# A change to a kernel

A Trainium2 kernel in Tile. Each change is traced through the code before it is run; then its result is given, and at the end why.

## The inputs

From the reference program:

~~~python
D_MODEL = 1024
BATCH = 1
SEQ = 512
DEPTH = 1
CHUNK = 64
EPS = 1e-6
HG_HEADS = 4
HG_DK = 128
HG_DV = 128
HG_WIDTH = HG_HEADS * HG_DK
HG_VWIDTH = HG_HEADS * HG_DV
DN_HEADS = 4
DN_DK = 128
DN_DV = 128
DN_KW = DN_HEADS * DN_DK
DN_VW = DN_HEADS * DN_DV
CONV_W = 4
D_FF = -(-8 * D_MODEL // (3 * 256)) * 256
IN_SIZES = (HG_WIDTH, HG_WIDTH, HG_VWIDTH, HG_VWIDTH,
            DN_KW, DN_KW, DN_VW,
            DN_VW, DN_HEADS, DN_HEADS,
            D_MODEL, D_MODEL)
IN_WIDTH = sum(IN_SIZES)
IN_SPLITS = tuple(int(s) for s in np.cumsum(IN_SIZES)[:-1])
kernel_name = "hgrn2_gdn_parallel_hybrid"
_drawn_inputs = setup_inputs
def setup_inputs(seed: int = 0) -> dict:
    key = jax.random.key(seed)
    ks = jax.random.split(key, 20)
    f32 = jnp.float32
    def nrm(k, shape, scale):
        return jax.random.normal(k, shape, f32) * scale
    def gain(k, n):
        return 1.0 + 0.02 * jax.random.normal(k, (DEPTH, n), f32)
    dt = jnp.exp(jax.random.uniform(ks[6], (DEPTH, DN_HEADS), f32, np.log(1e-3), np.log(1e-1)))
    return {
        "x": jax.random.normal(ks[0], (BATCH, SEQ, D_MODEL), f32),
        "hg_lower_bounds": nrm(ks[1], (DEPTH, HG_WIDTH), 0.1),
        "pre_mix_w": gain(ks[2], D_MODEL),
        "w_in": nrm(ks[3], (DEPTH, D_MODEL, IN_WIDTH), D_MODEL ** -0.5),
        "hg_norm_w": gain(ks[4], HG_DV),
        "conv_w": nrm(ks[5], (DEPTH, CONV_W, 2 * DN_KW + DN_VW), CONV_W ** -0.5),
        "dn_a_log": jnp.log(jax.random.uniform(ks[7], (DEPTH, DN_HEADS), f32, 1.0, 16.0)),
        "dn_dt_bias": dt + jnp.log(-jnp.expm1(-dt)),
        "dn_norm_w": gain(ks[8], DN_DV),
        "w_o_hg": nrm(ks[9], (DEPTH, HG_VWIDTH, D_MODEL), HG_VWIDTH ** -0.5),
        "w_o_dn": nrm(ks[10], (DEPTH, DN_VW, D_MODEL), DN_VW ** -0.5),
        "w_out": nrm(ks[11], (DEPTH, D_MODEL, D_MODEL), D_MODEL ** -0.5),
        "post_mix_w": gain(ks[12], D_MODEL),
        "pre_ffn_w": gain(ks[13], D_MODEL),
        "w_gate_up": nrm(ks[14], (DEPTH, D_MODEL, 2 * D_FF), D_MODEL ** -0.5),
        "w_down": nrm(ks[15], (DEPTH, D_FF, D_MODEL), D_FF ** -0.5),
        "post_ffn_w": gain(ks[16], D_MODEL),
    }
def setup_inputs(seed=0):
    import zlib
    import numpy as np
    out = dict(_drawn_inputs(seed))
    spreads = {}
    factors = {'hg_norm_w': 4.676,
     'dn_norm_w': 4.992,
     'post_mix_w': 3.503,
     'pre_ffn_w': 3.299,
     'post_ffn_w': 4.946}
    for name, (base, spread) in spreads.items():
        noise = np.random.default_rng([zlib.crc32(name.encode()), seed]).standard_normal(out[name].shape)
        drawn = base * np.exp(spread * noise) if base else spread * noise
        out[name] = __import__('jax').numpy.asarray(drawn.astype(out[name].dtype))
    for name, factor in factors.items():
        out[name] = (out[name] * factor).astype(out[name].dtype)
    return out
~~~

## The kernel

This version passes the check below. Parts that the changes do not touch are left out, as marked.

~~~python
import math
from contextlib import ExitStack, nullcontext
import numpy as np
import concourse.bass as bass
import concourse.tile as tile
from concourse import mybir
F32 = mybir.dt.float32
F32R = mybir.dt.float32r
BF16 = mybir.dt.bfloat16
U32 = mybir.dt.uint32
AF = mybir.ActivationFunctionType
ALU = mybir.AluOpType
P = 128
S = 512
D = 1024
KD = D // P
NC_ = S // P
NH = 4
DFF = 2816
NF = DFF // P
EPS = 1e-6
NEG = -30000.0
HG_LEVELS = (64, 32, 16, 8, 4, 2, 1)
HG_MASKS = (16, 8, 4, 2, 1)
OFF = dict(hg_q=0, hg_f=512, hg_i=1024, hg_g=1536, dn_q=2048, dn_k=2560, dn_v=3072,
           dn_g=3584, dn_ab=4096, m_a=4104, m_b=5128)
ORDER = ["dn_k", "dn_q", "hg_f", "dn_v", "hg_q", "dn_g", "hg_g", "m_b0", "m_b1", "m_a0", "m_a1"]
def _cols(name):
    if name in ("m_a0", "m_b0"):
        return OFF[name[:3]]
    if name in ("m_a1", "m_b1"):
        return OFF[name[:3]] + 512
    return OFF[name]
class K:
    def __init__(self, ctx, nc, tc, I, out):
        self.nc, self.tc, self.I, self.out = nc, tc, I, out
        e = ctx.enter_context
        self.cp = e(tc.tile_pool(name="cp", bufs=1))
        self.wp = e(tc.tile_pool(name="wp", bufs=1))
        self.bp = e(tc.tile_pool(name="bp", bufs=1))
        self.tp = e(tc.tile_pool(name="tp", bufs=1))
        self.dp = e(tc.tile_pool(name="dp", bufs=1, space=bass.MemoryType.DRAM))
        self.ps = e(tc.tile_pool(name="ps", bufs=1, space=bass.MemoryType.PSUM))
        self.n = self.ncol = self.nraw = 0
        self.log = {}
    def name(self, s):
        self.n += 1
        return f"{s}_{self.n}"
    def slot(self, i, shape, dt=F32):
        return self.bp.tile(shape, dt, tag=f"s{i}", name=self.name(f"s{i}"), bufs=1)
    def dct(self, shape=(P, NH, P), dt=F32):
        return self.tp.tile(list(shape), dt, tag="dct", name=self.name("dct"), bufs=9)
    def hct(self, shape=(P, NH, P), dt=F32):
        return self.tp.tile(list(shape), dt, tag="hct", name=self.name("hct"), bufs=7)
    def st(self):
        return self.tp.tile([P, NH, P], F32, tag="st", name=self.name("st"), bufs=3)
    def sm(self, shape, bufs=1):
        nm = self.name("sm")
        return self.cp.tile(shape, F32, tag=nm, name=nm, bufs=1)
    def col(self):
        if self.ncol % 16 == 0:
            self.cols = self.sm([P, 16])
        self.ncol += 1
        return self.cols[:, (self.ncol - 1) % 16:(self.ncol - 1) % 16 + 1]
    def bank(self, tag, bufs, shape):
        return self.ps.tile(list(shape), F32, tag=tag, name=self.name(tag), bufs=bufs)
    def mm_ps(self, shape=(P, 512)):
        return self.bank("mm", 3, shape)
    def dps(self, shape=(P, NH, P)):
        return self.bank("dps", 3, shape)
    def hps(self, shape=(P, NH, P)):
        return self.bank("hps", 2, shape)
    def wload(self, src, shape):
        nc = self.nc
        n = shape[1] * shape[2]
        with self.tc.high_priority():
            raw = self.wp.tile([P, 1040], F32, tag="raw", name=self.name("raw"), bufs=2)
            hi = self.wp.tile([P, 1040], F32R, tag="whi", name=self.name("whi"), bufs=3)
            lo = self.wp.tile([P, 1040], F32R, tag="wlo", name=self.name("wlo"), bufs=3)
            nc.sync.dma_start(out=raw[:, :n], in_=src)
            nc.scalar.copy(hi[:, :n], raw[:, :n])
            nc.vector.tensor_tensor(out=lo[:, :n], in0=raw[:, :n], in1=hi[:, :n].bitcast(F32),
                                    op=ALU.subtract)
        r = lambda t: t[:, :n].rearrange("p (a b) -> p a b", a=shape[1])
        return r(hi), r(lo)
    def mm3(self, ps, lh, ll, rh, rl, start, stop):
        mm = self.nc.tensor.matmul
        return [mm(ps, lh, rh, start=start, stop=False), mm(ps, lh, rl, start=False, stop=False),
                mm(ps, ll, rh, start=False, stop=stop)]
    def split(self, hi, lo, src, eng=None):
        self.nc.scalar.copy(hi, src)
        self.tt(lo, src, hi.bitcast(F32), ALU.subtract, eng)
    def dense_in(self, name, evac, x=None, fts=range(4)):
        xh, xl = x or (self.xhi, self.xlo)
        for ft in fts:
            wh, wl = self.wload(self.I["w_in_a"][ORDER.index(name) * 4 + ft], (P, KD, P))
            ps = self.mm_ps()
            for k in range(KD):
                for m in self.mm3(ps, wh[:, k, :], wl[:, k, :], xh[k // 4][:, k % 4, :], xl[k // 4][:, k % 4, :],
                                  k == 0, k == KD - 1):
                    self.log.setdefault(name, []).append(m)
            with self.tc.high_priority():
                evac(ft, ps)
        return m
    def sigmoid(self, out, in_, tmp=None):
        a = self.nc.scalar.activation
        t = tmp if tmp is not None else out
        a(t, in_, AF.Exp, scale=-1.0)
        a(t, t, AF.Ln, bias=self.one)
        a(out, t, AF.Exp, scale=-1.0)
    def tt(self, out, a, b, op, eng=None):
        (eng or self.nc.vector).tensor_tensor(out=out, in0=a, in1=b, op=op)
    def stt(self, out, a, s, b, op0, op1):
        self.nc.vector.scalar_tensor_tensor(out=out, in0=a, scalar=s, in1=b, op0=op0, op1=op1)
    def consts(self):
        nc, I = self.nc, self.I
        nc.scalar.preload_act_table_set("natural_log_exp_and_others")
        self.onesr = self.cp.tile([P, P], F32R, name="onesr")
        self.first = nc.vector.memset(self.onesr.bitcast(F32), 1.0)
        self.one = self.cp.tile([P, 1], F32, name="one")
        nc.vector.memset(self.one, 1.0)
        self.eps = self.cp.tile([P, 1], F32, name="eps")
        nc.vector.memset(self.eps, EPS)
        self.lnqs = self.cp.tile([P, 1], F32, name="lnqs")
        nc.vector.memset(self.lnqs, -0.5 * math.log(128.0))
        self.pmw = self.cp.tile([P, KD], F32, name="pmw")
        nc.gpsimd.dma_start(out=self.pmw, in_=I["pre_mix_w"])
        ncm = 3 + len(HG_MASKS)
        self.cm = self.cp.tile([P, ncm, P], F32, name="cm")
        self.ident, self.triu, self.negm = (self.cm[:, i, :] for i in range(3))
        self.hgm = {h: self.cm[:, 3 + i, :] for i, h in enumerate(HG_MASKS)}
        self.cw = self.cp.tile([P, 12, 4], F32, name="cw")
        self.hnw = self.cp.tile([P, 1], F32, name="hnw")
        self.dnw = self.cp.tile([P, 1], F32, name="dnw")
        self.albc = self.cp.tile([P, 2, 4], F32, name="albc")
        self.lbraw = self.cp.tile([P, 4], F32, name="lbraw")
    def load_consts(self):
        nc, I = self.nc, self.I
        nc.sync.dma_start(out=self.cm[:, 1:], in_=I["cmat"][:, 1:])
        nc.gpsimd.dma_start(out=self.cw, in_=I["conv_w"])
        nc.gpsimd.dma_start(out=self.hnw, in_=I["hg_norm_w"])
        nc.gpsimd.dma_start(out=self.dnw, in_=I["dn_norm_w"])
        nc.gpsimd.dma_start(out=self.lbraw, in_=I["hg_lower_bounds"])
        nc.gpsimd.dma_start(out=self.albc[:, 0, :], in_=I["dn_a_log"].partition_broadcast(P))
        nc.gpsimd.dma_start(out=self.albc[:, 1, :], in_=I["dn_dt_bias"].partition_broadcast(P))
    def start(self):
        nc, I = self.nc, self.I
        V, A = nc.vector, nc.scalar
# ... lines 149 to 156 left out
        for k in range(KD):
# ... lines 158 to 160 left out
            if k % 2 == 0:
                raw, hi, lo = (self.wp.tile([P, 1040], F32 if t == "raw" else F32R, tag=t, name=self.name(t), bufs=n)
# ... lines 163 to 182 left out
        A.activation(self.rstd, self.ssq, AF.Ln, scale=1.0 / D, bias=self.eps)
        A.activation(self.rstd, self.rstd, AF.Exp, scale=-0.5)
# ... lines 185 to 213 left out
    def normalise(self):
        self.xhi = [self.slot(i, [P, 4, S], F32R) for i in range(2)]
        self.xlo = [self.slot(2 + i, [P, 4, S], F32R) for i in range(2)]
        for k in range(KD):
            g, j = k // 4, k % 4
            x, h, pw = self.xr[g][:, j, :], self.xhi[g][:, j, :], self.pmw[:, k:k + 1]
            self.tt(x, x, self.rbc, ALU.mult, self.nc.gpsimd)
            self.nc.scalar.activation(h, x, AF.Copy, scale=pw)
            self.stt(self.xlo[g][:, j, :], x, pw, h.bitcast(F32), ALU.mult, ALU.subtract)
    def small_hg(self):
        nc = self.nc
        V, A = nc.vector, nc.scalar
# ... lines 226 to 242 left out
        A.activation(self.ln1m, lb, AF.Ln, scale=-1.0, bias=self.one)
        self.tt(self.dAB, self.ln1m, self.lnlb, ALU.subtract)
    def gates(self):
        nc = self.nc
        V, A = nc.vector, nc.scalar
# ... lines 248 to 254 left out
        A.activation(e, e, AF.Ln, bias=self.one)
# ... lines 256 to 264 left out
        A.activation(ea, ea, AF.Ln, bias=self.one)
# ... lines 266 to 270 left out
        self.tt(self.Gm, self.Gm, lnb.rearrange("p c h -> p (c h)"), ALU.subtract)
        gp = self.dps((16, P))
        nc.tensor.matmul(gp, g, self.triu, start=True, stop=True)
        gs = self.sm([16, P])
        A.copy(gs, gp)
        gd = self.dp.tile([16 * P], F32, name="gd")
        nc.gpsimd.dma_start(out=gd.rearrange("(a b) -> a b", a=16), in_=gs)
        self.gb = self.slot(8, [P, NC_, NH, P])
        self.gdma = nc.gpsimd.dma_start(out=self.gb.rearrange("p c h t -> p (c h t)"), in_=gd.partition_broadcast(P))
    def gates_late(self):
        V, A = self.nc.vector, self.nc.scalar
        self.gl = self.sm([P, NC_, 4])
        V.tensor_copy(self.gl, self.gb[:, :, :, P - 1])
        self.egl = self.sm([P, NC_, 4])
        A.activation(self.egl, self.gl, AF.Exp)
        self.kdw = self.sm([P, NC_, 4])
        self.tt(self.kdw, self.gl, self.Gm.rearrange("p (c h) -> p c h", c=NC_), ALU.subtract)
        A.activation(self.kdw, self.kdw, AF.Exp)
    def conv_evac(self, y, base, scale=None):
        def f(h, ps):
            if scale is not None:
                t = self.dct((P, 512))
                self.tt(t, ps, scale, ALU.mult)
                ps = t
            w = lambda j: self.cw[:, base + h, j:j + 1]
            self.nc.scalar.activation(y[:, h, :], ps, AF.Copy, scale=w(3))
            for s in (1, 2, 3):
                self.stt(y[:, h, s:], ps[:, :S - s], w(3 - s), y[:, h, s:], ALU.mult, ALU.add)
        return f
    def silu(self, y):
        for h in range(0, NH, 2):
            t = self.dct((P, 512)), self.dct((P, 512))
            for i in range(2):
                self.sigmoid(t[i], y[:, h + i, :])
                self.tt(y[:, h + i, :], y[:, h + i, :], t[i], ALU.mult)
    def colsum(self, sq, ct, ps, n=512, after=None):
        hi, lo = ct((P, n), F32R), ct((P, n), F32R)
        self.split(hi, lo, sq)
        ps = ps((P, n))
        with self.tc.issue_after(after.ins) if after else nullcontext():
            self.nc.tensor.matmul(ps, self.onesr, hi, start=True, stop=False)
            self.nc.tensor.matmul(ps, self.onesr, lo, start=False, stop=True)
        return ps
    def l2(self, y, qscale, after):
        nc = self.nc
        A = nc.scalar
        for h in range(NH):
            t = self.dct((P, 512))
            A.activation(t, y[:, h, :], AF.Square)
            ps = self.colsum(t, self.dct, self.dps, after=after[h])
            A.activation(t, ps, AF.Ln, bias=self.eps)
            if qscale:
                A.activation(t, t, AF.Exp, scale=-0.5, bias=self.lnqs)
            else:
                A.activation(t, t, AF.Exp, scale=-0.5)
            self.tt(y[:, h, :], y[:, h, :], t, ALU.mult)
    def dn_scratch(self):
        nc = self.nc
        z = self.dct((P, P))
        with self.tc.issue_after(self.gdma.ins):
            nc.gpsimd.memset(z, 0.0)
        t3 = [self.dp.tile([NC_ * NH, P + 1, P], F32, name=f"scr{i}") for i in range(3)]
        self.full = [t[:, :P, :].rearrange("h j i -> j h i") for t in t3]
        self.blk = lambda i, d, m, n, s=1: bass.AP(t3[i].tensor, t3[i].offset + d,
                                                   [[32 * P + 32, 4 * NC_ * NH], [s * P, m], [1, n]])
        nc.gpsimd.dma_start(out=self.full[2], in_=z.unsqueeze(1).to_broadcast([P, NC_ * NH, P]))
    def dn_decay(self, c):
        lm = self.dct()
        gmb = self.Gm[:, c * 4:c * 4 + 4].unsqueeze(2).to_broadcast([P, NH, P])
        self.tt(lm, self.gb[:, c], gmb, ALU.subtract)
        self.stt(lm, lm, 0.0, self.negm.unsqueeze(1).to_broadcast([P, NH, P]), ALU.min, ALU.add)
        self.nc.scalar.activation(lm, lm, AF.Exp)
        return lm
    def dn_early(self):
        nc = self.nc
        self.B = self.slot(9, [P, NC_, NH, P])
        self.U = self.slot(10, [P, NC_, NH, P])
        w = self.slot(15, [P, 2048])
        Bb = w[:, :1024].rearrange("p (i j) -> p i j", i=32)
        for c in range(NC_):
            self.dn_kk(c)
            if c % 2:
                hs = slice(c * NH - NH, c * NH + NH)
                nc.gpsimd.dma_start(out=self.full[0][:, hs], in_=self.B[:, c - 1:c + 1].rearrange("p c h t -> p (c h) t"))
        for i in range(2):
            nc.gpsimd.dma_start(out=Bb[i * 64:i * 64 + 64], in_=self.blk(0, 0, 32, 32))
        with self.tc.high_priority():
            self.dn_sub(Bb, w[:, 1024:1536].rearrange("p (i j) -> p i j", i=32), w[:, 1536:])
    def dn_kk(self, c):
        nc = self.nc
        cs = slice(c * P, c * P + P)
        lm = self.dn_decay(c)
        ps = self.dps()
        for h in range(NH):
            nc.tensor.matmul(ps[:, h, :], self.kT[:, h, cs], self.kT[:, h, cs], start=True, stop=True)
        self.tt(self.B[:, c], ps, lm, ALU.mult)
    def dn_sub(self, Bb, R, tmp):
        nc = self.nc
        V = nc.vector
        with self.tc.issue_after(self.first.ins):
            V.memset(R, 0.0)
        for i in range(2):
# ... lines 373 to 385 left out
    def dn_inv(self, between):
        nc = self.nc
        A, T = nc.scalar, nc.tensor
        CS = range(NC_)
        B, U = ([x[:, c] for c in CS] for x in (self.B, self.U))
        T0 = self.slot(14, [P, NC_, NH, P])
        Tm = [T0[:, c] for c in CS]
        between = iter(between)
        now = self.tc.high_priority
        def products(*lst):
            with now(), self.tc.issue_after(next(between).ins):
                for o, l, r in lst:
                    T.matmul(o, l, r, start=True, stop=True)
        halves = [(slice(i, i + 32), slice(i + 32, i + 64)) for i in (0, 64)]
        for L, _ in halves:
            nc.gpsimd.dma_start(out=T0[L, :, :, L].rearrange("p c h t -> p (c h) t"), in_=self.full[1][L, :, L])
        for c in (0, 2):
            hs = slice(c * NH, c * NH + 2 * NH)
            nc.gpsimd.dma_start(out=self.U[:, c:c + 2].rearrange("p c h t -> p (c h) t"), in_=self.full[2][:, hs])
        P1 = []
        for c in CS:
            ps = self.dps()
            P1.append(self.dct())
            for L, H in halves:
                products(*((ps[H, h, :32], B[c][L, h, H], Tm[c][L, h, L]) for h in range(NH)))
                with now():
                    A.copy(P1[c][H, :, :32].rearrange("p h (q e) -> p h e q", e=2),
                           ps[H, :, :32].rearrange("p h (e q) -> p h e q", e=2))
        for c in CS:
            ps = self.dps()
            for L, H in halves:
                products(*((ps[L, h, :32], P1[c][H, h, :32], U[c][H, h, H]) for h in range(NH)))
                with now():
                    A.mul(U[c][L, :, H], ps[L, :, :32], -1.0)
        for c in CS:
            ps = self.dps()
            with now(), self.tc.issue_after(next(between).ins):
                for h in range(NH):
                    T.transpose(ps[:64, h, :64], U[c][:64, h, :64], self.ident[:64, :64])
            Tm[c] = self.dct()
            with now():
                A.copy(Tm[c][:64, :, :64], ps[:64, :, :64])
        H = slice(64, P)
        L = slice(0, 64)
        P1 = []
        for c in CS:
            ps = self.dps()
            products(*((ps[H, h, L], B[c][L, h, H], Tm[c][L, h, L]) for h in range(NH)))
            P1.append(self.dct())
            with now():
                A.copy(P1[c][H, :, L], ps[H, :, L])
        for c in CS:
            ps = self.dps()
            products(*((ps[L, h, L], P1[c][H, h, L], U[c][H, h, H]) for h in range(NH)))
            with now():
                A.mul(U[c][L, :, H], ps[L, :, L], -1.0)
    def dn_prep(self, c):
        nc = self.nc
        A, T = nc.scalar, nc.tensor
        cs = slice(c * P, c * P + P)
        lm = self.dn_decay(c)
        ps = self.dps()
        for h in range(NH):
            T.matmul(ps[:, h, :], self.kT[:, h, cs], self.qT[:, h, cs], start=True, stop=True)
        self.tt(self.B[:, c], ps, lm, ALU.mult)
        ps = self.dps()
        for h in range(NH):
            T.transpose(ps[:, h, :], self.kT[:, h, cs], self.ident)
        eg = self.gb[:, c]
        A.activation(eg, eg, AF.Exp)
        self.stt(self.kT[:, :, cs], self.kT[:, :, cs], -1.0, eg, ALU.mult, ALU.mult)
        self.tt(self.qT[:, :, cs], self.qT[:, :, cs], eg, ALU.mult)
        self.tt(self.gb[:, c], ps, self.kdw[:, c, :].unsqueeze(2).to_broadcast([P, NH, P]), ALU.mult)
    def dn_step(self, c):
        nc = self.nc
        V, A, T = nc.vector, nc.scalar, nc.tensor
        cs = slice(c * P, c * P + P)
        ps = self.dps()
# ... lines 464 to 468 left out
        Y = self.dct()
        A.copy(Y, ps)
        ps = self.dps()
# ... lines 472 to 481 left out
        if c < NC_ - 1:
# ... lines 483 to 486 left out
            if c:
                for h in range(NH):
                    self.stt(Sn[:, h, :], self.Sd[:, h, :], self.egl[:, c, h:h + 1], ps[:, h, :],
                             ALU.mult, ALU.add)
            else:
                V.tensor_copy(Sn, ps)
            self.Sd = Sn
        return self.head_norm(c, o, self.gdn, self.odn, self.dct, self.dps)
    def head_norm(self, c, o, gate, dst, ct, ps):
        nc = self.nc
        A = nc.scalar
        cs = slice(c * P, c * P + P)
        r = ct((P, 512))
        A.activation(r, o.rearrange("p h t -> p (h t)"), AF.Square)
        og = ct()
        self.tt(og, o, gate[:, :, cs], ALU.mult)
        yield
        sp = self.colsum(r, ct, ps)
        A.activation(r, sp, AF.Ln, scale=1.0 / P, bias=self.eps)
        A.activation(r, r, AF.Exp, scale=-0.5)
        self.tt(og, og, r.rearrange("p (h t) -> p h t", h=NH), ALU.mult)
        hi, lo = dst
        self.split(hi[:, :, cs], lo[:, :, cs], og)
    def hg_prep(self):
        nc = self.nc
        V, A = nc.vector, nc.scalar
        f = self.hf
        self.hk = self.slot(13, [P, NC_, NH, P])
        for c in range(NC_):
            fc, kc = f[:, c], self.hk[:, c]
            e = self.hct()
            A.activation(e, fc, AF.Abs)
            A.activation(e, e, AF.Exp, scale=-1.0)
            A.activation(e, e, AF.Ln, bias=self.one)
            self.stt(kc, fc, 0.0, e, ALU.max, ALU.add)
            self.stt(fc, fc, 0.0, e, ALU.min, ALU.subtract)
            z = self.hct()
            for h in range(NH):
                A.activation(kc[:, h, :], kc[:, h, :], AF.Exp, scale=-1.0, bias=self.ln1m[:, h:h + 1])
                A.activation(z[:, h, :], fc[:, h, :], AF.Abs, bias=self.dAB[:, h:h + 1])
                V.tensor_scalar(out=fc[:, h, :], in0=fc[:, h, :], scalar1=self.ln1m[:, h:h + 1],
                                scalar2=self.lnlb[:, h:h + 1], op0=ALU.add, op1=ALU.max)
            A.activation(z, z, AF.Exp, scale=-1.0)
            A.activation(z, z, AF.Ln, bias=self.one)
            self.tt(z, z, fc, ALU.add)
            for h in range(NH):
                V.tensor_tensor_scan(out=fc[:, h, :], data0=self.onesr.bitcast(F32), data1=z[:, h, :], initial=0.0,
                                     op0=ALU.mult, op1=ALU.add)
    def hg_attn(self, c, out):
        nc = self.nc
        V, A, T = nc.vector, nc.scalar, nc.tensor
        b, k, q = self.hf[:, c], self.hk[:, c], self.hq[:, c]
        AT = self.hct()
        out.append(AT)
        pr = self.hct()
        self.tt(pr, k, q, ALU.mult, nc.gpsimd)
        ps = self.colsum(pr.rearrange("p h t -> p (h t)"), self.hct, self.hps)
        self.tt(AT, ps.rearrange("p (h t) -> p h t", h=NH), self.ident.unsqueeze(1).to_broadcast([P, NH, P]), ALU.mult)
        v = lambda x: x.rearrange("p h (n two) -> p h n two", two=2)
        bv, qv, kv, av = v(b), v(q), v(k), v(AT)
        E = self.hct((P, NH, 64))
        self.tt(E, bv[:, :, :, 1], bv[:, :, :, 0], ALU.subtract, nc.gpsimd)
        A.activation(E, E, AF.Exp)
        self.tt(E, E, qv[:, :, :, 1], ALU.mult)
        self.tt(E, E, kv[:, :, :, 0], ALU.mult)
        ps = self.colsum(E.rearrange("p h n -> p (h n)"), self.hct, self.hps, 256)
        V.copy_predicated(av[:, :, :, 1], self.hgm[1].rearrange("p (n two) -> p n two", two=2)[:, :, 1].bitcast(U32)
                          .unsqueeze(1).to_broadcast([P, NH, 64]), ps.rearrange("p (h n) -> p h n", h=NH))
        yield
        for lev in HG_LEVELS[:-1]:
            v = lambda x: x.rearrange("p h (n two t) -> p (h n) two t", two=2, t=lev)
            n = NH * P // (2 * lev)
            E = self.hct()
            Ev, bv, qv, kv = v(E), v(b), v(q), v(k)
            ref = bv[:, :, 0, lev - 1:lev].to_broadcast([P, n, lev])
            self.tt(Ev[:, :, 1, :], bv[:, :, 1, :], ref, ALU.subtract, nc.gpsimd)
            self.tt(Ev[:, :, 0, :], ref, bv[:, :, 0, :], ALU.subtract, nc.gpsimd)
            A.activation(E, E, AF.Exp)
            self.tt(Ev[:, :, 1, :], Ev[:, :, 1, :], qv[:, :, 1, :], ALU.mult)
            self.tt(Ev[:, :, 0, :], Ev[:, :, 0, :], kv[:, :, 0, :], ALU.mult)
            ps = self.hps()
            if lev >= 32:
                for i in range(0, P, 2 * lev):
                    for h in range(NH):
                        T.matmul(ps[i:i + lev, h, :lev], E[:, h, i:i + lev], E[:, h, i + lev:i + 2 * lev],
                                 start=True, stop=True)
                    A.copy(AT[i:i + lev, :, i + lev:i + 2 * lev], ps[i:i + lev, :, :lev])
                yield
                continue
            for h in range(NH):
                T.matmul(ps[:, h, :], E[:, h, :], E[:, h, :], start=True, stop=True)
            V.copy_predicated(AT, self.hgm[lev].bitcast(U32).unsqueeze(1).to_broadcast([P, NH, P]), ps)
            yield
    def hg_step(self, c, AT):
        nc = self.nc
        V, A, T = nc.vector, nc.scalar, nc.tensor
        b, k, q = self.hf[:, c], self.hk[:, c], self.hq[:, c]
        vv = lambda h: self.vhg[:, c, h * P:h * P + P]
        o = self.hps()
        for h in range(NH):
            T.matmul(o[:, h, :], vv(h), AT[:, h, :], start=(h == 0), stop=(c == 0), skip_group_check=True)
        if c < NC_ - 1:
            kd = self.hct()
            self.tt(kd, b[:, :, P - 1:P].to_broadcast([P, NH, P]), b, ALU.subtract, nc.gpsimd)
            A.activation(kd, kd, AF.Exp)
            self.tt(kd, kd, k, ALU.mult)
            ps = self.hps()
            for h in range(NH):
                T.transpose(ps[:, h, :], kd[:, h, :], self.ident)
            kt = self.hct()
            A.copy(kt, ps)
            ps = self.hps()
            for h in range(NH):
                T.matmul(ps[:, h, :], kt[:, h, :], vv(h), start=True, stop=True)
        A.activation(b, b, AF.Exp)
        if c:
            self.tt(q, q, b, ALU.mult)
            for h in range(NH):
                T.matmul(o[:, h, :], self.Sh[:, h, :], q[:, h, :], start=False, stop=True, skip_group_check=True)
        if c < NC_ - 1:
            Sn = self.st()
            if c:
                for h in range(NH):
                    self.stt(Sn[:, h, :], self.Sh[:, h, :], b[:, h, P - 1:P], ps[:, h, :],
                             ALU.mult, ALU.add)
            else:
                V.tensor_copy(Sn, ps)
            self.Sh = Sn
        return self.head_norm(c, o, self.ghg, self.ohg, self.hct, self.hps)
    def gate_evac(self, g, w):
        def f(h, ps):
            t = g[:, h, :]
            self.sigmoid(t, ps)
            self.stt(t, ps, w, t, ALU.mult, ALU.mult)
        return f
    def mixers(self):
        nc = self.nc
        V, A = nc.vector, nc.scalar
        cm = lambda t: (lambda h, ps: A.copy(t[:, :, h, :], ps.rearrange("p (c t) -> p c t", c=NC_)))
        run = lambda g: [None for _ in g]
        self.kT = self.slot(11, [P, NH, S])
        self.dense_in("dn_k", self.conv_evac(self.kT, 4, self.rbc), self.u)
        self.normalise()
        with self.tc.issue_after(self.lasta.ins), self.tc.issue_after(self.lastv.ins):
            self.gates()
            self.small_hg()
        self.dn_scratch()
        self.silu(self.kT)
        self.hf = self.slot(6, [P, NC_, NH, P])
        self.dense_in("hg_f", cm(self.hf), fts=range(2))
        self.l2(self.kT, False, [self.log["hg_f"][i] for i in (30, 34, 38, 42)])
        self.dn_early()
        self.dense_in("hg_f", cm(self.hf), fts=range(2, 4))
        self.gates_late()
        self.qT = self.slot(12, [P, NH, S])
        self.dense_in("dn_q", self.conv_evac(self.qT, 0))
        self.silu(self.qT)
        self.vT = self.slot(7, [P, NH, S])
        self.dense_in("dn_v", self.conv_evac(self.vT, 8))
        self.l2(self.qT, True, [self.log["dn_v"][i] for i in (38, 50, 62, 74)])
        self.gdn = self.slot(5, [P, NH, S])
        self.dense_in("dn_g", self.gate_evac(self.gdn, self.dnw))
        early, eg = {}, {}
        def qe(i, ps):
            early[i] = self.hct((P, 512))
            A.copy(early[i], ps)
        def gge(i, ps):
            eg[i] = self.hct((P, 512))
            self.sigmoid(eg[i], ps)
            self.stt(eg[i], ps, self.hnw, eg[i], ALU.mult, ALU.mult)
        self.hg_prep()
        self.silu(self.vT)
        self.dense_in("hg_q", qe)
        self.dense_in("hg_g", gge, fts=range(2))
        self.dn_inv((self.log["hg_q"] + self.log["hg_g"])[43::3])
        for c in range(NC_):
            self.dn_prep(c)
        self.odn = [self.slot(14 + i, [P, NH, S], F32R) for i in range(2)]
        prev = None
        for c in range(NC_):
            n = self.dn_step(c)
            next(n)
            if prev:
                run(prev)
            prev = n
        run(prev)
        early_b = self.dp.tile([4, P, S], F32, name="early_b")
        def gate_out(ft, ps):
            t = self.hct((P, 512))
            self.sigmoid(t, ps)
            nc.gpsimd.dma_start(out=early_b[ft], in_=t)
        self.dense_in("m_b0", gate_out)
        self.hq = self.slot(11, [P, NC_, NH, P])
        self.ghg = self.slot(12, [P, NH, S])
        for i in range(4):
            nc.gpsimd.tensor_copy(self.hq[:, :, i, :], early[i].rearrange("p (c t) -> p c t", c=NC_))
        for i in range(2):
            nc.gpsimd.tensor_copy(self.ghg[:, i, :], eg[i])
        at = []
        run(self.hg_attn(0, at))
        self.dense_in("hg_g", self.gate_evac(self.ghg, self.hnw), fts=range(2, 4))
        self.ohg = [self.slot(7 + i, [P, NH, S], F32R) for i in range(2)]
        for c in range(NC_):
            nxt = self.hg_attn(c + 1, at) if c + 1 < NC_ else iter(())
            for _ in range(3):
                next(nxt, None)
            n = self.hg_step(c, at[c])
            next(n)
            run(nxt)
            run(n)
        self.mb = [self.slot(9 + i, [P, NH, S]) for i in range(2)]
        nc.gpsimd.dma_start(out=self.mb[0], in_=early_b.rearrange("f p t -> p f t"))
        def y_dn(ft, ps):
            y = self.mb[ft // 4][:, ft % 4, :]
            if ft < 4:
                self.tt(y, ps, y, ALU.mult)
            else:
                A.copy(y, ps)
        self.y_proj(0, self.odn, y_dn)
        def gate_b(ft, ps):
            self.sigmoid(ps, ps)
            y = self.mb[1][:, ft, :]
            self.tt(y, ps, y, ALU.mult)
        self.dense_in("m_b1", gate_b)
        self.ma = [self.slot((6, 13)[i], [P, NH, S]) for i in range(2)]
        for i in range(2):
            self.dense_in(f"m_a{i}", lambda ft, ps: self.sigmoid(self.ma[i][:, ft, :], ps))
    def y_proj(self, m, o, evac):
        for ch in range(4):
            wh, wl = self.wload(self.I["w_o"][m, ch], (P, 4, 256))
            for f2 in range(2):
                sl = slice(f2 * P, f2 * P + P)
                ps = self.mm_ps()
                for k in range(4):
                    self.mm3(ps, wh[:, k, sl], wl[:, k, sl], o[0][:, k, :], o[1][:, k, :], k == 0, k == 3)
                evac(ch * 2 + f2, ps)
    def y_hg(self, ft, ps):
        t = self.ma[ft // 4][:, ft % 4, :]
        self.tt(t, ps, t, ALU.mult)
        self.tt(t, t, self.mb[ft // 4][:, ft % 4, :], ALU.add)
        self.split(self.mhi[ft // 4][:, ft % 4, :], self.mlo[ft // 4][:, ft % 4, :], t)
    def merge(self):
        self.mhi = [self.slot(i, [P, 4, S], F32R) for i in range(2)]
        self.mlo = [self.slot(2 + i, [P, 4, S], F32R) for i in range(2)]
        self.y_proj(1, self.ohg, self.y_hg)
    def rstd_of(self, parts, n):
        A = self.nc.scalar
        r, bias = self.col(), self.eps
        if len(parts) == 2:
            bias = self.col()
            self.nc.vector.tensor_scalar(out=bias, in0=parts[0], scalar1=1.0 / n, scalar2=EPS, op0=ALU.mult, op1=ALU.add)
        A.activation(r, parts[-1], AF.Ln, scale=1.0 / n, bias=bias)
        A.activation(r, r, AF.Exp, scale=-0.5)
        return r
    def out_proj(self):
        nc = self.nc
        A, T = nc.scalar, nc.tensor
# ... lines 744 to 749 left out
        W = []
# ... lines 751 to 768 left out
        def mms(c, ps, nh, ks):
            ts = slice(c * P, c * P + P)
            for k in ks:
                wh, wl = (w[:, k % 2, :] for w in W[nh * 4 + k // 2])
                mh, ml = self.mhi[k // 4][:, k % 4, ts], self.mlo[k // 4][:, k % 4, ts]
                T.matmul(ps, mh, wh, start=k == 0, stop=False)
                T.matmul(ps, mh, wl, start=False, stop=False)
                T.matmul(ps, ml, wh, start=False, stop=k == KD - 1)
        def post(c, v):
            ts = slice(c * P, c * P + P)
            for nh in range(2):
                ps = self.dps()
                for j in range(4):
                    T.transpose(ps[:, j, :], v[nh][:, j * P:j * P + P], self.ident)
                self.split(self.vhi[nh][:, :, ts], self.vlo[nh][:, :, ts], ps)
# ... lines 784 to 814 left out
    def operand(self, src):
        if self.half is None:
            self.half = [self.wp.tile([P, 1040], F32R, tag=t, name=self.name(t), bufs=3) for t in ("whi", "wlo")]
            o = [t[:, :512] for t in self.half]
        else:
            o = [t[:, 512:1024] for t in self.half]
            self.half = None
        self.split(o[0], o[1], src)
        return o
    def block_sums(self, A, tmp, dst):
        hi, lo = A
        H, L = slice(256, 512), slice(0, 256)
# ... lines 827 to 829 left out
        S_ = [([], []) for _ in range(4)]
        for j in (slice(0, 2), slice(2, 4)):
            def block(i, t, eng=None):
                a = tmp()
                self.tt(a, hi[i][:, j, t].bitcast(F32), lo[i][:, j, t].bitcast(F32), ALU.add, eng)
                return a
            def put(i, src):
                d = dst(i, j)
                self.split(d[0], d[1], src)
                for o, x in zip(S_[i], d):
                    o += [x[:, 0], x[:, 1]]
# ... lines 841 to 853 left out
    def winograd(self, raw, A, c12, c21, c22):
        nc = self.nc
        with self.tc.high_priority(offset=200):
            B11, _, B22, B21 = (raw[:, i] for i in range(4))
            t13, t24 = (self.wp.tile([P, 1040], F32, tag="raw", name=self.name("raw"), bufs=2)[:, :1024]
# ... lines 859 to 862 left out
            W = [[t.rearrange("p (k f) -> p k f", k=4) for t in self.operand(x)]
# ... lines 864 to 868 left out
        def first():
            prod(0, "A11", X, True)
            with now():
                nc.scalar.copy(s1, X)
            prod(1, "S1", Wb, True)
            with now():
                self.tt(s15, Wb, s1, ALU.add)
        def second():
            prod(2, "S2", Y, True)
            with now():
                self.tt(s16, Y, s1, ALU.add)
            prod(3, "A12", X, False)
            prod(4, "S3", Y, False)
            with now():
                self.tt(c22, Y, s15, ALU.add)
            prod(5, "S4", Wb, False)
            with now():
                self.tt(c12, Wb, s16, ALU.add)
        def third():
            prod(6, "A22", Y, False)
            with now():
                self.tt(c21, Y, s1, ALU.add)
        return X, first, second, third
    def product(self, i, W, A, ps, start):
        wh, wl = W
        ah, al = A
        mm = self.nc.tensor.matmul
        for k in range(4):
            mm(ps, wh[:, k, :], ah[k], start=start and k == 0, stop=False, skip_group_check=True)
            mm(ps, wh[:, k, :], al[k], start=False, stop=False, skip_group_check=True)
            mm(ps, wl[:, k, :], ah[k], start=False, stop=k == 3, skip_group_check=True)
    def ftmp(self):
        if self.fhalf is None:
            self.fhalf = self.hct((P, 512))
            return self.fhalf[:, :256]
        t, self.fhalf = self.fhalf[:, 256:], None
        return t
    def ffn(self):
        nc = self.nc
        A = nc.scalar
        self.half = self.fhalf = None
        gt = []
        def gslot(i):
            if i % 4 == 0:
                gt.append(self.slot((4, 13, 11, 12, 14, 15)[i // 4], [P, 4, S]))
            return gt[i // 4][:, i % 4, :]
        def mms(ps, w, ts):
            for k in range(KD):
                self.mm3(ps[:, ts], w[0][:, k, :], w[1][:, k, :], self.vhi[k // 4][:, k % 4, ts],
                         self.vlo[k // 4][:, k % 4, ts], k == 0, k == KD - 1)
        load = lambda ft, gu: self.wload(self.I["w_gu"][ft, gu], (P, KD, P))
        def evac(t, g, u):
            with self.tc.high_priority():
                self.sigmoid(t, g)
                self.tt(t, t, g, ALU.mult)
                self.tt(t, t, u, ALU.mult)
# ... lines 925 to 934 left out
        L = self.block_sums((self.vhi, self.vlo), lambda: next(sp), lambda i, j: (so[i][:, 0, j], so[i][:, 1, j]))
# ... lines 936 to 974 left out
    def down(self):
        nc = self.nc
        A, T, g = nc.scalar, nc.tensor, nc.gpsimd
        L, H = slice(0, 256), slice(256, 512)
        KT = 4
        now = self.tc.high_priority
        def left(k, half):
            with self.tc.high_priority():
                t = self.hct((P, 2, 256), F32R)
                self.split(t[:, 0], t[:, 1], self.gt[k // 4][:, k % 4, half * 256:half * 256 + 256])
            return t
        def prod(ps, a, w, c, st, sp, n=slice(0, 512), off=0):
            ts = slice(c % 2 * P, c % 2 * P + P)
            gh, gl = a[:, 0, ts], a[:, 1, ts]
            cols = slice(off + n.start, off + n.stop)
            T.matmul(ps[:, n], gh, w[0][:, cols], start=st, stop=False, skip_group_check=True)
            T.matmul(ps[:, n], gh, w[1][:, cols], start=False, stop=False, skip_group_check=True)
            T.matmul(ps[:, n], gl, w[0][:, cols], start=False, stop=sp, skip_group_check=True)
        def load(k):
            return [x[:, 0] for x in self.wload(self.I["w_down"][k], (P, 1, D))]
# ... lines 995 to 1001 left out
        def square(src, acc):
            A.activation(self.dct((P, 512))[:, :src.shape[-1]], src, AF.Square, accum_out=acc)
        def residual(o, r, h, pool=False):
            if pool:
                A.activation(o, o, AF.Copy, scale=r)
                self.tt(o, o, h, ALU.add, g)
            else:
                self.stt(o, o, r, h, ALU.mult, ALU.add)
        def finish(c, ps):
            for nh in range(2):
                square(ps[nh], sq[c][nh])
                self.tt(fc(c, nh), ps[nh], w1[nh], ALU.mult)
            r = self.rstd_of(sq[c], D)
            for nh in range(2):
                residual(fc(c, nh), r, self.h[c][nh])
                nc.sync.dma_start(out=self.out[c, :, nh * 512:nh * 512 + 512], in_=fc(c, nh))
        ps = {(c, nh): self.dps((P, 512)) if c * 2 + nh < 3 else self.mm_ps() for c in range(2) for nh in range(2)}
# ... lines 1019 to 1024 left out
        held = [[self.slot(i, [P, 2, D], F32R) for i in js] for js in ((8, 9), (10, 0))]
        late = []
        for k in range(NF):
# ... lines 1028 to 1030 left out
            else:
                i = k - NF + KT
                with now():
                    raw = self.wp.tile([P, 1040], F32, tag="raw", name=self.name("raw"), bufs=2)[:, :D]
# ... lines 1035 to 1049 left out
        bias, r, parts = self.col(), self.col(), [self.col() for _ in range(2)]
# ... lines 1051 to 1054 left out
        Z = [self.mm_ps() for _ in range(2)]
# ... lines 1056 to 1066 left out
        A.activation(r, parts[1], AF.Ln, scale=1.0 / D, bias=bias)
        A.activation(r, r, AF.Exp, scale=-0.5)
        for nh, n in ((1, slice(0, 512)), (0, L), (0, H)):
            o = fc(3, nh)[:, n]
            residual(o, r, self.h[3][nh][:, n], n is L)
            nc.sync.dma_start(out=self.out[3, :, nh * 512 + n.start:nh * 512 + n.stop], in_=o)
    def run(self):
        for f in (self.consts, self.start, self.mixers, self.merge, self.out_proj, self.ffn, self.down):
            f()
# ... lines 1076 to 1110 left out
def kernel(**inputs):
# ... lines 1112 to 1115 left out
    arrays, I = {}, {}
    for n, a in layouts(inputs).items():
        arrays[f"in_{n}_dram"] = a
        I[n] = nc.dram_tensor(f"in_{n}_dram", a.shape, mybir.dt.from_np(a.dtype), kind="ExternalInput").ap()
    out = nc.dram_tensor("out_0_dram", (1, S, D), F32, kind="ExternalOutput").ap()
# ... lines 1121 to 1126 left out
~~~

## The check

Each version is built for the chip and then run in the instruction-level simulator with its race detector on. The run must end, and the outputs must be finite and agree with the reference within bounds. A version can fail by a data race, a semaphore race, a deadlock, NaN or inf, wrong values, a read of memory that it has not written, or a refusal by the build. The simulator fills memory that was never written with NaN and refuses most reads of bytes that still belong to an earlier tile. Tile gives a tile its slot at its first write; tiles of one tag take their slots in the order in which the code first writes them, while other ready work may be reordered; a deadlock over slots is found when the kernel is built.

## Change 1, to the kernel above

~~~diff
--- before.py
+++ after.py
@@ -319,11 +319,10 @@
             A.activation(t, y[:, h, :], AF.Square)
             ps = self.colsum(t, self.dct, self.dps, after=after[h])
             A.activation(t, ps, AF.Ln, bias=self.eps)
-            if qscale:
-                A.activation(t, t, AF.Exp, scale=-0.5, bias=self.lnqs)
-            else:
+            e = A.activation(t, t, AF.Exp, scale=-0.5, bias=self.lnqs) if qscale else \
                 A.activation(t, t, AF.Exp, scale=-0.5)
-            self.tt(y[:, h, :], y[:, h, :], t, ALU.mult)
+            m = nc.vector.tensor_tensor(out=y[:, h, :], in0=y[:, h, :], in1=t, op=ALU.mult)
+        return e, m
     def dn_scratch(self):
         nc = self.nc
         z = self.dct((P, P))
@@ -532,7 +531,18 @@
             for h in range(NH):
                 V.tensor_tensor_scan(out=fc[:, h, :], data0=self.onesr.bitcast(F32), data1=z[:, h, :], initial=0.0,
                                      op0=ALU.mult, op1=ALU.add)
-    def hg_attn(self, c, out):
+    def hg_decay(self, c, lev):
+        v = lambda x: x.rearrange("p h (n two t) -> p (h n) two t", two=2, t=lev)
+        n = NH * P // (2 * lev)
+        E = self.hct()
+        Ev, bv, kv = v(E), v(self.hf[:, c]), v(self.hk[:, c])
+        ref = bv[:, :, 0, lev - 1:lev].to_broadcast([P, n, lev])
+        self.tt(Ev[:, :, 1, :], bv[:, :, 1, :], ref, ALU.subtract, self.nc.gpsimd)
+        self.tt(Ev[:, :, 0, :], ref, bv[:, :, 0, :], ALU.subtract, self.nc.gpsimd)
+        self.nc.scalar.activation(E, E, AF.Exp)
+        self.tt(Ev[:, :, 0, :], Ev[:, :, 0, :], kv[:, :, 0, :], ALU.mult)
+        return E
+    def hg_attn(self, c, out, decays={}):
         nc = self.nc
         V, A, T = nc.vector, nc.scalar, nc.tensor
         b, k, q = self.hf[:, c], self.hk[:, c], self.hq[:, c]
@@ -555,15 +565,9 @@
         yield
         for lev in HG_LEVELS[:-1]:
             v = lambda x: x.rearrange("p h (n two t) -> p (h n) two t", two=2, t=lev)
-            n = NH * P // (2 * lev)
-            E = self.hct()
-            Ev, bv, qv, kv = v(E), v(b), v(q), v(k)
-            ref = bv[:, :, 0, lev - 1:lev].to_broadcast([P, n, lev])
-            self.tt(Ev[:, :, 1, :], bv[:, :, 1, :], ref, ALU.subtract, nc.gpsimd)
-            self.tt(Ev[:, :, 0, :], ref, bv[:, :, 0, :], ALU.subtract, nc.gpsimd)
-            A.activation(E, E, AF.Exp)
+            E = decays[lev] if lev in decays else self.hg_decay(c, lev)
+            Ev, qv = v(E), v(q)
             self.tt(Ev[:, :, 1, :], Ev[:, :, 1, :], qv[:, :, 1, :], ALU.mult)
-            self.tt(Ev[:, :, 0, :], Ev[:, :, 0, :], kv[:, :, 0, :], ALU.mult)
             ps = self.hps()
             if lev >= 32:
                 for i in range(0, P, 2 * lev):
@@ -582,20 +586,20 @@
         V, A, T = nc.vector, nc.scalar, nc.tensor
         b, k, q = self.hf[:, c], self.hk[:, c], self.hq[:, c]
         vv = lambda h: self.vhg[:, c, h * P:h * P + P]
-        o = self.hps()
+        o = self.dps()
         for h in range(NH):
             T.matmul(o[:, h, :], vv(h), AT[:, h, :], start=(h == 0), stop=(c == 0), skip_group_check=True)
         if c < NC_ - 1:
-            kd = self.hct()
+            kd = self.dct()
             self.tt(kd, b[:, :, P - 1:P].to_broadcast([P, NH, P]), b, ALU.subtract, nc.gpsimd)
             A.activation(kd, kd, AF.Exp)
             self.tt(kd, kd, k, ALU.mult)
-            ps = self.hps()
+            ps = self.dps()
             for h in range(NH):
                 T.transpose(ps[:, h, :], kd[:, h, :], self.ident)
-            kt = self.hct()
+            kt = self.dct()
             A.copy(kt, ps)
-            ps = self.hps()
+            ps = self.dps()
             for h in range(NH):
                 T.matmul(ps[:, h, :], kt[:, h, :], vv(h), start=True, stop=True)
         A.activation(b, b, AF.Exp)
@@ -612,7 +616,7 @@
             else:
                 V.tensor_copy(Sn, ps)
             self.Sh = Sn
-        return self.head_norm(c, o, self.ghg, self.ohg, self.hct, self.hps)
+        return self.head_norm(c, o, self.ghg, self.ohg, self.dct, self.dps)
     def gate_evac(self, g, w):
         def f(h, ps):
             t = g[:, h, :]
@@ -634,31 +638,35 @@
         self.silu(self.kT)
         self.hf = self.slot(6, [P, NC_, NH, P])
         self.dense_in("hg_f", cm(self.hf), fts=range(2))
-        self.l2(self.kT, False, [self.log["hg_f"][i] for i in (30, 34, 38, 42)])
+        norm = self.l2(self.kT, False, [self.log["hg_f"][i] for i in (30, 34, 38, 42)])
         self.dn_early()
         self.dense_in("hg_f", cm(self.hf), fts=range(2, 4))
-        self.gates_late()
+        with self.tc.issue_after(norm[0].ins), self.tc.issue_after(norm[1].ins):
+            self.gates_late()
         self.qT = self.slot(12, [P, NH, S])
         self.dense_in("dn_q", self.conv_evac(self.qT, 0))
         self.silu(self.qT)
         self.vT = self.slot(7, [P, NH, S])
         self.dense_in("dn_v", self.conv_evac(self.vT, 8))
-        self.l2(self.qT, True, [self.log["dn_v"][i] for i in (38, 50, 62, 74)])
         self.gdn = self.slot(5, [P, NH, S])
         self.dense_in("dn_g", self.gate_evac(self.gdn, self.dnw))
-        early, eg = {}, {}
+        self.l2(self.qT, True, [self.log["dn_g"][i] for i in (6, 18, 30, 42)])
+        early_q, early_g, early_b = (self.dp.tile([n, P, S], F32, name=f"early_{t}") for n, t in ((4, "q"), (2, "g"), (4, "b")))
         def qe(i, ps):
-            early[i] = self.hct((P, 512))
-            A.copy(early[i], ps)
+            t = self.hct((P, 512))
+            A.copy(t, ps)
+            nc.gpsimd.dma_start(out=early_q[i], in_=t)
         def gge(i, ps):
-            eg[i] = self.hct((P, 512))
-            self.sigmoid(eg[i], ps)
-            self.stt(eg[i], ps, self.hnw, eg[i], ALU.mult, ALU.mult)
+            t = self.hct((P, 512))
+            self.sigmoid(t, ps)
+            self.stt(t, ps, self.hnw, t, ALU.mult, ALU.mult)
+            nc.gpsimd.dma_start(out=early_g[i], in_=t)
         self.hg_prep()
         self.silu(self.vT)
         self.dense_in("hg_q", qe)
         self.dense_in("hg_g", gge, fts=range(2))
         self.dn_inv((self.log["hg_q"] + self.log["hg_g"])[43::3])
+        early_e = {lev: self.hg_decay(0, lev) for lev in HG_LEVELS[:5]}
         for c in range(NC_):
             self.dn_prep(c)
         self.odn = [self.slot(14 + i, [P, NH, S], F32R) for i in range(2)]
@@ -670,7 +678,6 @@
                 run(prev)
             prev = n
         run(prev)
-        early_b = self.dp.tile([4, P, S], F32, name="early_b")
         def gate_out(ft, ps):
             t = self.hct((P, 512))
             self.sigmoid(t, ps)
@@ -678,12 +685,11 @@
         self.dense_in("m_b0", gate_out)
         self.hq = self.slot(11, [P, NC_, NH, P])
         self.ghg = self.slot(12, [P, NH, S])
-        for i in range(4):
-            nc.gpsimd.tensor_copy(self.hq[:, :, i, :], early[i].rearrange("p (c t) -> p c t", c=NC_))
-        for i in range(2):
-            nc.gpsimd.tensor_copy(self.ghg[:, i, :], eg[i])
+        for c in range(NC_):
+            nc.gpsimd.dma_start(out=self.hq[:, c], in_=early_q[:, :, c * P:c * P + P].rearrange("f p t -> p f t"))
+        nc.gpsimd.dma_start(out=self.ghg[:, :2], in_=early_g.rearrange("f p t -> p f t"))
         at = []
-        run(self.hg_attn(0, at))
+        run(self.hg_attn(0, at, early_e))
         self.dense_in("hg_g", self.gate_evac(self.ghg, self.hnw), fts=range(2, 4))
         self.ohg = [self.slot(7 + i, [P, NH, S], F32R) for i in range(2)]
         for c in range(NC_):
~~~

### Trace

1. The hunks, in order.
- `l2`: the two Exp branches become one expression, `self.tt` becomes a direct `nc.vector.tensor_tensor`, and `e, m` of the last head are returned.
- `hg_decay(c, lev)`: new. It makes one `hct` tile E, with two gpsimd subtracts, one Exp, and a multiply of half 0 by k.
- `hg_attn`: gains `decays`. It takes E from there or from `hg_decay`, and multiplies only half 1 by q.
- `hg_step`: `o`, `ps`, `ps` move from `hps` to `dps`; `kd`, `kt` move from `hct` to `dct`; `head_norm` gets `dct`/`dps`.
- `mixers`: `gates_late` is wrapped in two `issue_after`s, and the q `l2` moves behind `dn_g`.
- `mixers`: `early_q`, `early_g`, `early_b` become DRAM tiles, so `qe` and `gge` spill by DMA. `early_e` holds five decays made after `dn_inv`. `hq` and `ghg[:, :2]` are refilled by DMA, and `hg_attn(0, at, early_e)` uses the decays.

2. `l2`. Does the operation change? For k, `A.activation(t, t, AF.Exp, scale=-0.5)`; for q, with `bias=self.lnqs`. Same operands as before, and the loop runs four heads, so `e` and `m` are bound. `norm[0]` is a ScalarE instruction and `norm[1]` a VectorE one, both issued before `gates_late`. The added edges run from earlier code to later code and close no cycle.

3. The moved q `l2`. `self.log["dn_g"]` gets 4 ft × 8 k × 3 = 96 entries, so indices 6, 18, 30, 42 exist. `self.dense_in("dn_g", ...)` precedes the call, so the instructions exist too. The reader of normalised `qT` is `dn_prep`, `T.matmul(ps[:, h, :], self.kT[:, h, cs], self.qT[:, h, cs], ...)`, which is written later. The data dependency covers it.

4. `hg_decay` arithmetic. With lev=64, n = 4·128/128 = 4, and E views as [P, 4, 2, 64]. Half 1 is bv₁−ref and half 0 is ref−bv₀, then Exp, then half 0 times k. Later half 1 is multiplied by q. The products equal the old ones; only the order differs. Inputs for c=0 are `hf[:, 0]` and `hk[:, 0]`, written by `hg_prep`, which is called before `early_e`. `hf[:, 0]` is overwritten by `A.activation(b, b, AF.Exp)` only in `hg_step(0)`, after all these reads. The values stand.

5. Spills. `early_q` is [4, P, S]; `early_q[i]` is [P, 512] and so is `t`. The refill `early_q[:, :, c*P:c*P+P]` rearranged to p f t is [P, 4, P], matching `self.hq[:, c]`. `early_g` to `ghg[:, :2]` is [P, 2, 512] on both sides. The permutation is on the DRAM side and the SBUF side keeps partitions in dim 0, as the Trainium skill's DMA page asks. The DMAs go out on gpsimd with no cast. Writers of each name precede its reader, and Tile orders them through the tile.

6. `hg_step` on `dps` (3 banks). For c=1: `o` takes one, the transposes take a second, freed by `A.copy(kt, ps)`, and the state product takes a third. `o` is read by Square and `tt(og...)` before the yield, and the state `ps` by the `stt` into Sn. The `head_norm` colsum then finds a bank. `dct` holds 9; `kd`, `kt`, `r`, `og`, `hi`, `lo` make 6. No pressure shows here, since `dn_step` work of the same tag has ended by that point.

7. `hct` has `bufs=7`, and the diff leaves that alone. Question: how many stay live at once around `early_e`? `HG_LEVELS[:5]` is (64, 32, 16, 8, 4), so five E tiles are first written after `dn_inv`. Earlier `hct` users are the `hg_prep` pairs, `qe` and `gge` tiles. They end at their DMAs or last reads and free their slots. Each E's last accessor is its level's matmuls in `hg_attn(0)`. So 5 of 7 slots are held until then.

8. `gate_out` in `m_b0` runs with the 2 remaining slots. Each `t` is written by `sigmoid` and freed after its DMA to `early_b[ft]`. Four trips rotate through 2 slots and finish.

9. `hg_attn(0)`, first trip. `AT = self.hct()` takes no slot yet, since its first write is after the colsum. `self.tt(pr, k, q, ...)` gives `pr` slot 6 of 7. In `colsum`, `hi, lo = ct((P, n), F32R), ct((P, n), F32R)` with `ct = self.hct`. `self.nc.scalar.copy(hi, src)` gives `hi` slot 7. Then `self.tt(lo, src, hi.bitcast(F32), ALU.subtract, eng)` reads `pr` and `hi` while writing `lo`. `lo` needs an eighth slot, and neither `pr` nor `hi` can be freed before that instruction.

10. Can one of the five E tiles be freed first by reordering? The q multiply of E(64) can run early, since `hq` is a separate slot. Its release waits for `T.matmul(ps[i:i + lev, h, :lev], E[...], E[...])` into `ps = self.hps()`. In the `hps` tag, the colsum bank of `pr` is first written earlier in code order, and tiles of one tag are first written in that order. That colsum is `matmul(ps, self.onesr, hi)` followed by `lo`. Suppose `hi`'s matmul alone claims the first bank.

11. That leaves the lev=1 colsum bank (`n=256`), also ahead of the lev=64 bank in the `hps` order. Its operands are `E = self.hct((P, NH, 64))` and its own `hi`, `lo`, all `hct` tiles first written after the stuck `lo`. So the lev=64 matmuls cannot start before `lo` gets a slot, and `lo` gets one only after an E is freed. The loop closes.

12. Could fewer than five be held? `decays[lev] if lev in decays` uses every one of the five keys in `HG_LEVELS[:-1]`, so none is unused or freed early. Before the change no E existed before its level, and `pr`, `hi`, `lo`, `AT` fitted in 7. The demand is now 5 + 3 = 8.

13. Left-out lines of `dn_step`, `dn_sub` and others do not enter this: the printed `hct` definition, `HG_LEVELS` and `colsum` settle the count. The moved spills, the `dps` moves and the arithmetic all close. The slot cycle on `hct` holds on every schedule and comes at build time, ahead of any simulation. The forecast is a deadlock over slots, found by the build.

Verdict before the run: it deadlocks (chance of passing: 4 in 100).

### Result

The version deadlocked.

~~~text
DeadlockException: Deadlock detected!
Tile hct_376_2428 (needed by I-2430, InstTensorTensor from kernel.py::112) is waiting for a slot of tag 'hct' of pool 'tp' (bufs=7); all of that tag's slots are held by hct_286_1979, hct_287_1984, hct_288_1989, hct_289_1994, hct_290_1999, hct_374_2425, hct_375_2427.
Tile s6_539_3317 (needed by I-3350, InstActivation from kernel.py::108) is waiting for a slot of tag 's6' of pool 'bp' (bufs=1); all of that tag's slots are held by s6_92_672.
Tile mm_556_3427 (needed by I-3428, InstMatmult from kernel.py::88) is waiting for a slot of tag 'mm' of pool 'ps' (bufs=3); all of that tag's slots are held by mm_544_3325, mm_548_3359, mm_552_3393.
Tile whi_566_3524 (needed by I-3527, InstTensorCopy from kernel.py::81) is waiting for a slot of tag 'whi' of pool 'wp' (bufs=3); all of that tag's slots are held by whi_554_3422, whi_558_3456, whi_562_3490.
Tile raw_577_3595 (needed by I-3598, InstDMACopy from kernel.py::80) is waiting for a slot of tag 'raw' of pool 'wp' (bufs=2); all of that tag's slots are held by raw_565_3523, raw_569_3557.
If the tiles on a line above must be live at the same time, raise bufs= for their tag or give some of them another tag.
  line 1127, in kernel: with _tile.TileContext(nc) as tc:
~~~

## Why change 1 failed

Another version passed the same check. Against the failing version:

~~~diff
--- before.py
+++ after.py
@@ -52,6 +52,8 @@
         return self.tp.tile(list(shape), dt, tag="dct", name=self.name("dct"), bufs=9)
     def hct(self, shape=(P, NH, P), dt=F32):
         return self.tp.tile(list(shape), dt, tag="hct", name=self.name("hct"), bufs=7)
+    def spill(self):
+        return self.tp.tile([P, 512], F32, tag="out", name=self.name("out"), bufs=1)
     def st(self):
         return self.tp.tile([P, NH, P], F32, tag="st", name=self.name("st"), bufs=3)
     def sm(self, shape, bufs=1):
@@ -548,18 +550,18 @@
         b, k, q = self.hf[:, c], self.hk[:, c], self.hq[:, c]
         AT = self.hct()
         out.append(AT)
-        pr = self.hct()
+        pr = self.dct()
         self.tt(pr, k, q, ALU.mult, nc.gpsimd)
-        ps = self.colsum(pr.rearrange("p h t -> p (h t)"), self.hct, self.hps)
+        ps = self.colsum(pr.rearrange("p h t -> p (h t)"), self.dct, self.hps)
         self.tt(AT, ps.rearrange("p (h t) -> p h t", h=NH), self.ident.unsqueeze(1).to_broadcast([P, NH, P]), ALU.mult)
         v = lambda x: x.rearrange("p h (n two) -> p h n two", two=2)
         bv, qv, kv, av = v(b), v(q), v(k), v(AT)
-        E = self.hct((P, NH, 64))
+        E = self.dct((P, NH, 64))
         self.tt(E, bv[:, :, :, 1], bv[:, :, :, 0], ALU.subtract, nc.gpsimd)
         A.activation(E, E, AF.Exp)
         self.tt(E, E, qv[:, :, :, 1], ALU.mult)
         self.tt(E, E, kv[:, :, :, 0], ALU.mult)
-        ps = self.colsum(E.rearrange("p h n -> p (h n)"), self.hct, self.hps, 256)
+        ps = self.colsum(E.rearrange("p h n -> p (h n)"), self.dct, self.hps, 256)
         V.copy_predicated(av[:, :, :, 1], self.hgm[1].rearrange("p (n two) -> p n two", two=2)[:, :, 1].bitcast(U32)
                           .unsqueeze(1).to_broadcast([P, NH, 64]), ps.rearrange("p (h n) -> p h n", h=NH))
         yield
@@ -653,11 +655,11 @@
         self.l2(self.qT, True, [self.log["dn_g"][i] for i in (6, 18, 30, 42)])
         early_q, early_g, early_b = (self.dp.tile([n, P, S], F32, name=f"early_{t}") for n, t in ((4, "q"), (2, "g"), (4, "b")))
         def qe(i, ps):
-            t = self.hct((P, 512))
+            t = self.spill()
             A.copy(t, ps)
             nc.gpsimd.dma_start(out=early_q[i], in_=t)
         def gge(i, ps):
-            t = self.hct((P, 512))
+            t = self.spill()
             self.sigmoid(t, ps)
             self.stt(t, ps, self.hnw, t, ALU.mult, ALU.mult)
             nc.gpsimd.dma_start(out=early_g[i], in_=t)
@@ -679,7 +681,7 @@
             prev = n
         run(prev)
         def gate_out(ft, ps):
-            t = self.hct((P, 512))
+            t = self.spill()
             self.sigmoid(t, ps)
             nc.gpsimd.dma_start(out=early_b[ft], in_=t)
         self.dense_in("m_b0", gate_out)
~~~

The message reports slot starvation on tag `hct` (`bufs=7`). `early_e = {lev: self.hg_decay(0, lev) for lev in HG_LEVELS[:5]}` first writes five E tiles, `hct_286_1979` to `hct_290_1999`. Each stays held until its level's matmuls in `hg_attn(0, at, early_e)`.

There `pr` and colsum's `hi` (`hct_374_2425`, `hct_375_2427`) take slots six and seven. The subtract writing `lo` (`hct_376_2428`, I-2430) needs an eighth while reading `pr` and `hi`, so neither can be released. No E can be released either. Its matmuls write a later `hps` tile, behind the lev=1 colsum bank, whose operands are `hct` tiles first written after the stuck `lo`. Five plus three is eight.

The rule, that a tile whose tag has every slot held must wait, comes from the message; slot at first write and order within a tag come from the check's statement. The s6, mm, whi and raw waits are likely consequences.

In the passing kernel the same colsum lines were safe because no E tile was made before its own level, and the early q and g tiles were copied out first.

The repair gives `pr`, both colsum splits and the lev=1 `E` to `dct`, leaving five E, `AT` and the lev=2 E: seven at most. It also gives the `qe`, `gge` and `gate_out` tiles a tag of their own, `out`; the message's seven holders include none of them. That removes the cycle rather than silencing the check.

On a chip. The build stops while the instructions are being ordered, so no program exists and nothing reaches a chip.

The trace in hindsight. The forecast was right, by the right cause. Steps 9 to 11 decided it: `pr` and `hi` fill slots six and seven, `lo` is the eighth, and the `hps` order keeps every E from being released. The message's seven holders match that count, with `AT` holding no slot.

Step 1 is false in one detail: "`early_q`, `early_g`, `early_b` become DRAM tiles". `early_b` was already `self.dp.tile([4, P, S], ...)`; only its creation moved earlier.

The trace's clearance of the spills, the moved `l2` and the `dps` moves is supported by the later version's pass, which keeps those edits but moves the spill tiles from `hct` to the tag `out`. The slot count rested on no left-out line; step 6's remark that the `dn_step` work has ended rests in part on lines of `dn_step` that are left out.

To carry over. When work is hoisted so that several tiles of one tag stay live until a later consumer, add to them the tiles of that tag which must be live together before that consumer can run, and compare with `bufs`. Check also whether the consumer's PSUM tag order lets a held tile be released first.
